# A change to a kernel

A Trainium2 kernel in raw Bass. Each change is traced through the code before it is run; then its result is given, and at the end why.

## The inputs

From the reference program:

~~~python
D_MODEL = 1024
BATCH = 1
SEQ = 1024
DEPTH = 1
MIX_WIDTH = 512
N_BRANCH = 4
MLA_HEADS = 8
QK_NOPE = 64
QK_ROPE = 32
V_HEAD = 64
Q_LORA = 384
KV_LORA = 256
ROPE_THETA = 10000.0
Q_BLOCK = 128
POOL_WINDOWS = (2, 4, 8, 16)
POOL_GROUP = MIX_WIDTH // 4
SSD_HEADS = 8
SSD_HEADDIM = 64
SSD_GROUPS = 2
SSD_STATE = 64
SSD_CHUNK = 128
CONV_WIDTH = 4
SSD_XBC = SSD_HEADS * SSD_HEADDIM + 2 * SSD_GROUPS * SSD_STATE
LRU_BLOCKS = 8
LRU_BLOCK = MIX_WIDTH // LRU_BLOCKS
LRU_C = 8.0
D_FF = 4 * D_MODEL
PLE_DIM = 256
EPS = 1e-6
SPLIT_SIZES = (Q_LORA, KV_LORA, QK_ROPE,
               MIX_WIDTH,
               MIX_WIDTH, SSD_XBC, SSD_HEADS,
               MIX_WIDTH, MIX_WIDTH,
               N_BRANCH * D_MODEL)
IN_COLS = sum(SPLIT_SIZES)
GRID_W = 64
CTX_LEN = 256
CHUNK = 64
GLA_HEADS = 4
GLA_DK = 64
GLA_DV = 128
GLA_GATE_RANK = 16
GLA_GATE_TAU = 16.0
RET_HEADS = 4
RET_DK = 128
RET_DV = 128
RET_GAMMA_EXP0 = 5
ROPE_BASE = 10000.0
N_EXPERTS = 16
EXPERT_FF = 1408
def setup_inputs(seed=0):
    out = dict(first_inputs(seed))
    for name, value in second_inputs(seed + 1).items():
        if name != "x":
            out[name + "_2"] = value
    return out
def setup_inputs(seed=0):
    import zlib
    import numpy as np
    out = dict(_drawn_inputs(seed))
    spreads = {}
    factors = {'q_norm': 8.0,
     'kv_norm': 8.0,
     'ssd_conv_b': 7.222,
     'lru_conv_b': 3.253,
     'lru_b_a': 64.0,
     'lru_b_i': 64.0,
     'g_ple': 7.845,
     'norm1_w_2': 4.745,
     'gla_gate_b_2': 5.283,
     'gla_norm_w_2': 8.0,
     'ret_norm_w_2': 8.0,
     'norm2_w_2': 6.914}
    for name, (base, spread) in spreads.items():
        noise = np.random.default_rng([zlib.crc32(name.encode()), seed]).standard_normal(out[name].shape)
        drawn = base * np.exp(spread * noise) if base else spread * noise
        out[name] = jnp.asarray(drawn.astype(out[name].dtype))
    for name, factor in factors.items():
        out[name] = (out[name] * factor).astype(out[name].dtype)
    return out
~~~

## The kernel

This version passes the check below. Parts that the changes do not touch are left out, as marked.

~~~python
from contextlib import ExitStack
import numpy as np
import concourse.bass as bass
from concourse import mybir
F32 = mybir.dt.float32
F32R = mybir.dt.float32r
I32 = mybir.dt.int32
U32 = mybir.dt.uint32
ALU = mybir.AluOpType
AF = mybir.ActivationFunctionType
AX = mybir.AxisListType
EPS = 1e-6
T = 1024
# ... lines 14 to 20 left out
def offsets(table):
    out, at = {}, 0
# ... lines 23 to 31 left out
        self.at, self.holder, self.strict = {}, {}, False
# ... lines 33 to 36 left out
    def bank(self, b, *event):
        was = self.holder.get(b, ("none",))
        self.holder[b] = event
        return self(*was)
class Sem:
    def __init__(self, count, sem, by):
        self.count, self.sem, self.by, self.n, self.total = count, sem, by, 0, by
    def up(self, *event):
        self.n += self.by
        if event:
            self.count.at[event] = (self.sem, self.n)
        return self.sem, self.by
# ... lines 49 to 55 left out
    def wait_ge(self, sem, value):
        return self
    def then_inc(self, sem, by):
        return self
# ... lines 60 to 67 left out
        self.gen, self.at, self.u = gen, at, 0
    def fill(self, n, *point, least=0):
        for _ in range(n):
# ... lines 71 to 73 left out
        self.at[point] = self.u
# ... lines 75 to 77 left out
        self.at[point] = 10 ** 6
# ... lines 79 to 81 left out
        self.at[point] = self.u
class Follow:
    def __init__(self, gen, at):
        self.gen, self.at, self.u = gen, at, 0
# ... lines 86 to 90 left out
def program(nc, I, out):
    ctx = ExitStack()
    on = Count()
# ... lines 94 to 100 left out
    def sb(name, n, dt=F32, c=ctx, p=128):
        base[name] = nc.sbuf_base
        return c.enter_context(nc.sbuf_tensor(name, [p, n], dt))[:, :]
    def scratch(name, shape):
        return nc.dram_tensor(name, shape, F32, kind="Internal").ap()
# ... lines 106 to 119 left out
    bank = [ctx.enter_context(nc.psum_tensor(f"bank{i}", [128, 512], F32))[:, :] for i in range(8)]
# ... lines 121 to 127 left out
    def half(h):
        return slice(h * 512, h * 512 + 512)
# ... lines 130 to 134 left out
    WH, WL = sb("WH", 2048, F32R), sb("WL", 2048, F32R)
    WR = sb("WR", 3 * 1024)
    stg = sb("stg", 2048)
    res = sb("res", 8 * T)
    aq2 = sb("aq2", 2 * T)
    acq, ac2 = aq2[:, 0:T], aq2[:, T:2 * T]
    md = sb("md", 96)
    mod = md.rearrange("p (m s) -> p m s", s=2)
    cs_ = sb("cs_", 24)
    cf = sb("cf", 16)
    sb("XH_pad", 8, c=c1)
    XH, XL = sb("XH", 8 * T, F32R, c1), sb("XL", 8 * T, F32R, c1)
    first = on.first = sem("first").sem
    def xc(j):
        return res[:, j * T:(j + 1) * T]
    def xs(size, hi=None, lo=None, off=0):
        hi, lo = (XH, XL) if hi is None else (hi, lo)
        return lambda k, a, b: (hi[:, off + k * size + a:off + k * size + b], lo[:, off + k * size + a:off + k * size + b])
    tiles = [(I["w_in"][m], 8) for m in range(60)]
    tiles += [(I["w_branch"][m], 4) for m in range(32)] + [(I["w_out"][m], 8) for m in range(8)]
# ... lines 155 to 161 stand in the diff
    N_OUT, N_FF, N_PLE, N_OUT2 = 92, 100, 196, N_IN2 + 29
    NT = len(tiles)
    w_raw = [dma_sem(f"w_raw{i}") for i in range(3)]
    w_hi, w_lo, w_used = sem("w_hi"), sem("w_lo"), sem("w_used")
    def w_load(e, n):
        if n >= NT:
            return
        src, K = tiles[n]
        if n >= 3:
            e.wait_ge(*on("w_lo", n - 3))
        e.dma_start(WR[:, n % 3 * 1024:n % 3 * 1024 + K * 128], src).then_inc(*w_raw[n % 3].up("w_raw", n))
    def w_split_hi(e, n):
        if n >= NT:
            return
        m = tiles[n][1] * 128
        raw, hi = WR[:, n % 3 * 1024:n % 3 * 1024 + m], WH[:, n % 2 * 1024:n % 2 * 1024 + m]
        if n >= 2:
            e.wait_ge(*on("w_used", n - 2))
        e.wait_ge(*on("w_raw", n))
        e.activation(hi, raw, AF.Copy).then_inc(*w_hi.up("w_hi", n))
    def w_split_lo(e, n):
        if n >= NT:
            return
        m = tiles[n][1] * 128
        raw, hi = WR[:, n % 3 * 1024:n % 3 * 1024 + m], WH[:, n % 2 * 1024:n % 2 * 1024 + m]
        e.wait_ge(*on("w_hi", n))
        e.tensor_tensor(WL[:, n % 2 * 1024:n % 2 * 1024 + m], raw, hi.bitcast(F32), ALU.subtract).then_inc(
            *w_lo.up("w_lo", n))
    def gemm_steps(e, n, x, a, b, bk, last, at_k=None):
        K, j = tiles[n][1], n % 2 * 1024
        e.wait_ge(*on("w_lo", n))
        for k in range(K):
            whi, wlo = (w[:, j + k * 128:j + k * 128 + 128] for w in (WH, WL))
            xhi, xlo = x(k, a, b)
# ... lines 196 to 202 left out
        mm.then_inc(*w_used.up("gemm", n, a))
        if last:
            on.at["w_used", n] = on.at["gemm", n, a]
    def gemm(*args):
        for _ in gemm_steps(*args):
            pass
# ... lines 209 to 214 left out
    def rstd_act(e, r, D, n, banks, key):
# ... lines 216 to 218 left out
        for h in range(0, n, 512):
            b, m = banks[h // 512], min(512, n - h)
            e.wait_ge(*on(*key, "sum", h // 512))
            e.activation(r[:, h:h + m], bank[b][:, 0:m], AF.Ln, scale=1.0 / D, bias=cn("eps")).then_inc(
                *act_norm.up(*key, "mean", h // 512))
        for h in range(0, n, 512):
            m = min(512, n - h)
            e.wait_ge(*on(*key, "mean", h // 512))
            e.activation(r[:, h:h + m], r[:, h:h + m], AF.Exp, scale=-0.5).then_inc(
# ... lines 228 to 240 left out
    def first_sp(e):
        e.dma_start(par, I["par"]).then_inc(*d_par.up())
        e.dma_start(con, I["con"][:, 0:NCON1]).then_inc(*d_par.up("par"))
        for j in range(4):
            e.dma_start(res[:, 2 * j * T:(2 * j + 2) * T].rearrange("p (a t) -> p a t", a=2),
                        I["xT"][2 * j:2 * j + 2].rearrange("a p t -> p a t")).then_inc(*d_x[j].up("x", j))
        for n in range(3):
            w_load(e, n)
    def first_pe(e):
        e.wait_ge(*on("par"))
        e.wait_ge(*on("a0.sum", 7))
        rstd_pe(e, acq, T, (0, 1), ("a0",))
    def first_act(e):
        for j in range(8):
            e.wait_ge(*on("x", j // 2))
            if j > 2:
                e.wait_ge(*on("a0.sum", j - 2))
# ... lines 258 to 263 left out
        for h in range(2):
            for j in range(8):
                e.wait_ge(*on("a0.x", h, j))
                o = j * T + h * 512
                e.activation(XH[:, o:o + 512], xc(j)[:, half(h)], AF.Copy).then_inc(*a0_act.up("a0.hi", h, j))
        e.wait_ge(*on("par"))
        e.activation(cf, pr("cc", 0, 16), AF.Tanh, scale=0.5).then_inc(*a0_act.up("a0.cf"))
    def first_dve(e):
        for j in range(1, 8):
# ... lines 273 to 275 left out
            e.tensor_tensor(acq, acq, sq[:, j % 2 * T:j % 2 * T + T], ALU.add).then_inc(*a0_dve.up("a0.sum", j))
# ... lines 277 to 318 left out
    def inproj_act(e):
        for m in range(60):
            for h in range(2):
                if h == 0 or m >= 28:
                    e.wait_ge(*on("gemm", m, h * 512))
# ... lines 324 to 330 left out
    def inproj_dve(e):
        for m in range(60):
            for h in range(2):
                if h == 1 and m < 28:
                    e.wait_ge(*on("gemm", m, 512))
# ... lines 336 to 392 left out
    def attention_sp(e, st):
        join(e, "first")
        e.dma_start(posr[0:1, :], I["positions"]).then_inc(*d_mla[2].up("mla.pos_in"))
        e.dma_start(uqr, I["w_uq"][:, 1536:3072]).then_inc(*d_mla[0].up("mla.uqr"))
        e.dma_start(vw, I["w_ukv"][:, 1024:2048]).then_inc(*d_mla[1].up("mla.vw"))
        e.dma_start(uq, I["w_uq"][:, 0:1536]).then_inc(*d_mla[3].up())
        e.dma_start(ukv, I["w_ukv"][:, 0:1024]).then_inc(*d_mla[3].up("mla.uq"))
# ... lines 400 to 415 left out
    def attention_pe(e, st):
# ... lines 417 to 423 left out
        for s, key in enumerate(("q", "kv")):
            e.wait_ge(*on("mla.sum", s))
# ... lines 426 to 514 left out
    def attention_act(e, st):
# ... lines 516 to 518 left out
        e.activation(cosT, tB, AF.Sin, scale=0.5).then_inc(*mla_act.up("mla.trig"))
# ... lines 520 to 531 left out
        for tc in range(8):
            e.wait_ge(*on("mla.vp", tc))
            e.activation(vN[:, tc * 512:tc * 512 + 512], bank[B_S[tc % 2][0]][:, :], AF.Copy).then_inc(
# ... lines 535 to 537 left out
        for a in range(2):
            e.activation(k_[a][64:96, :], kr[64:96, :], AF.Copy).then_inc(*mla_act.up())
        attention_proj_act(e, 0, 1)
        st.upto("mla.proj", 0)
        for i in range(4):
            attention_exp_act(e, i, 0)
            attention_exp_act(e, i, 1)
            for u in range(16):
# ... lines 546 to 550 left out
                for k0 in range(0, qb + 1, 4):
# ... lines 552 to 555 left out
                    e.activation(PT[:, a * 2048:a * 2048 + 2048].rearrange("p (k q) -> p k q", k=8)[
                                     :, k0:k0 + kn, ql * 128:ql * 128 + 128],
                                 bank[B_T][:, 0:kn * 128].rearrange("p (k q) -> p k q", q=128), AF.Copy).then_inc(
# ... lines 559 to 565 left out
    def attention_proj_act(e, i, n):
        dst = (q_, k_)[n]
        for h in range(2):
            b = B_S[n][h]
            e.wait_ge(*on("mla.proj", i, n, h))
            e.activation(dst[0][0:64, half(h)], bank[b][0:64, :], AF.Copy).then_inc(*mla_act.up())
            e.activation(dst[1][0:64, half(h)], bank[b][64:128, :], AF.Copy).then_inc(
# ... lines 573 to 578 left out
        for a in range(2):
            hh = 2 * i + a
            e.activation(q_[a][64:96, :], rp[32 * (hh % 4):32 * (hh % 4) + 32, hh // 4 * T:(hh // 4 + 1) * T],
                         AF.Copy).then_inc(*mla_act.up())
    def attention_exp_act(e, i, u):
# ... lines 584 to 590 left out
        for h, k, m in spans((qb + 1) * 128):
            e.activation(Pm[:, u % 2 * T + h:u % 2 * T + h + m], bank[B_S[u % 2][k]][:, 0:m], AF.Exp,
                         bias=mst[:, c4 + 2:c4 + 3], scale=SC, accum_out=mst[:, c4 + 3 + k:c4 + 4 + k]).then_inc(
# ... lines 594 to 596 left out
        V = mla_dve
# ... lines 598 to 664 left out
        for _ in steps:
            pass
    def attention_scale_dve(e, i, u):
        V = mla_dve
# ... lines 669 to 685 left out
        V = mla_dve
# ... lines 687 to 703 left out
        e.activation(t1, t1, AF.Exp, scale=-1.0).then_inc(*A.up(*key, "exp"))
# ... lines 705 to 729 left out
        for _ in log1p_steps(*args):
# ... lines 731 to 802 left out
    def ssd_pe_(e, st):
# ... lines 804 to 847 left out
        for p_ in range(4):
# ... lines 849 to 856 left out
            for i in range(2):
                e.wait_ge(*on("ssd.L", 2 * p_ + i))
# ... lines 859 to 891 left out
        V = ssd_dve
# ... lines 893 to 906 left out
    def ssd_act_(e, st):
        A = ssd_act
# ... lines 909 to 916 left out
        for n, j in enumerate(CONV):
            e.wait_ge(*on("ssd.conv", n))
            e.activation(Eb, xb[:, j * T:(j + 1) * T], AF.Tanh).then_inc(*A.up("ssd.tanh", n))
            st.upto("ssd.conv", n)
        for cc in range(8):
            e.wait_ge(*on("ssd.bmT", cc))
            e.activation(bmN[:, cc * 128:cc * 128 + 128], bank[6 + cc % 2][:, 0:128], AF.Copy).then_inc(
# ... lines 924 to 940 left out
        for j in range(4):
            e.wait_ge(*on("ssd.z_in", j))
            e.wait_ge(*(on("ssd.z", j - 1) if j else on("ssd.skip", 3, 1)))
            e.activation(Lb[:, 0:T], CB[:, j % 2 * T:j % 2 * T + T], AF.Tanh, scale=0.5).then_inc(*A.up("ssd.zt", j))
# ... lines 945 to 961 left out
    def ssd_dve_(e, st):
        V = ssd_dve
# ... lines 964 to 974 left out
        for n, j in enumerate(CONV):
# ... lines 976 to 979 left out
            e.wait_ge(*on("ssd.tanh", n))
# ... lines 981 to 1031 left out
    def ssd_pre_dve(e, h):
        V = ssd_dve
# ... lines 1034 to 1048 left out
        e.tensor_tensor(Lh, Lh, CB[:, g * T:(g + 1) * T], ALU.mult).then_inc(*V.up("ssd.L", h))
# ... lines 1050 to 1084 left out
    def lru_pe_(e, st):
        e.wait_ge(*on("lru.w"))
        for j in range(4):
            st.fill(18, "lru.gate", j)
            e.wait_ge(*on("lru.conv", j))
            for s in range(2):
                for k in range(2):
                    b = B_S[s][k]
                    e.wait_ge(*on.bank(b, "lru.tanh", j, s, k))
# ... lines 1094 to 1100 left out
    def lru_act_(e, st):
        A = lru_act
# ... lines 1103 to 1106 left out
        for j in range(4):
            st.upto("lru.gate", j)
            for s, dst in enumerate((lt1, lt2)):
                for k in range(2):
# ... lines 1111 to 1113 left out
                    e.activation(dst[:, half(k)], bank[B_S[s][k]][:, :], AF.Tanh, scale=0.5,
                                 bias=hb[:, 4 * s + j:4 * s + j + 1]).then_inc(*A.up("lru.tanh", j, s, k))
            e.wait_ge(*on("lru.la", j))
            e.activation(tj(av, j), lt1, AF.Exp).then_inc(*A.up())
            e.activation(tj(mv, j), lt1, AF.Tanh, scale=-1.0).then_inc(*A.up("lru.am", j))
# ... lines 1119 to 1123 left out
        for j in range(4):
# ... lines 1125 to 1129 left out
            e.activation(lt1, lt1, AF.Tanh, scale=0.7978845608028654).then_inc(*A.up("lru.gt", j))
        st.upto("lru", "end")
    def lru_dve_(e, st):
        V = lru_dve
# ... lines 1134 to 1144 left out
        for j in range(4):
# ... lines 1146 to 1150 left out
            e.wait_ge(*on("lru.tanh", j, 1, 1))
# ... lines 1152 to 1187 left out
    def pool_first_sp(e):
        e.dma_start(wp, I["w_pool"]).then_inc(*d_pl[2].up("pl.w"))
# ... lines 1190 to 1213 left out
    def pool_act(e, st):
        for g in range(4):
            st.upto("pool", g)
            for k in range(2):
# ... lines 1218 to 1220 left out
                e.activation(tj(yo, g % 2)[:, half(k)], bank[B_S[g % 2][k]][:, :], AF.Copy,
                             scale=pr("pool_scale", g)).then_inc(*pl_act.up("pl.y", g, k))
    def pool_dve(e, st):
        V = pl_dve
# ... lines 1225 to 1236 left out
            d = ptmp[:, n * 1040:(n + 1) * 1040]
            e.wait_ge(*V.now)
            e.tensor_tensor(d[:, 16:32], cur[:, 16:32], cn("icnt", 16 * g, 16 * g + 16), ALU.mult).then_inc(*V.up())
            e.wait_ge(*V.now)
            e.tensor_tensor(d[:, 16:32], d[:, 16:32], rw[:, 16:32], ALU.subtract).then_inc(*V.up())
            e.scalar_tensor_tensor(d[:, 32:], cur[:, 32:], 1.0 / (2 << g), rw[:, 32:], ALU.mult, ALU.subtract).then_inc(
                *V.up("pl.d", g))
    c2 = ExitStack()
    yr, gr, mrg = sb("yr", 4 * T, c=c2), sb("gr", 3 * T, c=c2), sb("mrg", 8 * T, c=c2)
    c2.close()
    c2 = ExitStack()
    YH, YL = sb("YH", 8 * T, F32R, c2), sb("YL", 8 * T, F32R, c2)
    c2.close()
# ... lines 1250 to 1256 stand in the diff
    pl2_act, pl2_dve, pl2_pool = sem("act_ple"), sem("dve_ple"), sem("pool_ple")
    d_gate = [dma_sem(f"gate{i}") for i in range(3)]
    d_yin = [dma_sem(f"y_in{i}") for i in range(4)]
    d_xin = [dma_sem(f"x_in{i}") for i in range(2)]
    d_ada = [dma_sem(f"ada{i}") for i in range(2)]
    d_p = dma_sem("p_in")
    def q_slot(i):
        return stg[:, i % 4 * 512:i % 4 * 512 + 512]
    def f_slot(i):
        return stg[:, i % 2 * 512:i % 2 * 512 + 512]
    rN = stg[:, T:2 * T]
    def y_ready(e, b):
        for s in ((d_y[0],), d_yp, (d_y[2],), (d_y[3],))[b]:
# ... lines 1270 to 1278 left out
    def branch_sp(e):
# ... lines 1280 to 1294 left out
        for m in range(8):
            for h in range(2):
                if m:
                    e.wait_ge(*on("wo.ev", m - 1, h))
                e.dma_start(ac2[:, half(h)], I["xT"][m][:, half(h)]).then_inc(*d_xin[h].up("wo.x", m, h))
# ... lines 1300 to 1305 left out
    def branch_pe(e):
        for n in range(32):
            b, m = divmod(n, 8)
            off = b % 2 * 4 * T
            for h in range(2):
                bk = (2 * n + h) % 8
                e.wait_ge(*on.bank(bk, "br.ev", n, h))
                gemm(e, 60 + n, xs(T, off=off), h * 512, h * 512 + 512, bk, h == 1,
                     (lambda k: e.wait_ge(*on("br.ylo", 4 * b + k))) if m + h == 0 else None)
        for m in range(8):
            for h in range(2):
                bk = (2 * m + h) % 8
                e.wait_ge(*on.bank(bk, "wo.ev", m, h))
                gemm(e, N_OUT + m, xs(T), h * 512, h * 512 + 512, bk, h == 1,
                     (lambda k: e.wait_ge(*on("wo.lo", h, k))) if m == 0 else None)
    def branch_y_act(e, b, j):
# ... lines 1322 to 1324 left out
        if b > 1:
            e.wait_ge(*on("w_used", 60 + 8 * (b - 2) + 7))
        e.activation(XH[:, o:o + T], tj(yr, n % 4), AF.Copy).then_inc(*br_act.up("br.yhi", n))
    def branch_act(e):
# ... lines 1329 to 1338 left out
        for h in range(2):
            for j in range(8):
                o = j * T + h * 512
                e.wait_ge(*on("br.acc", 24 + j, h))
                e.wait_ge(*on("w_used", 91))
                e.activation(XH[:, o:o + 512], mrg[:, o:o + 512], AF.Copy).then_inc(*br_act.up("wo.hi", h, j))
# ... lines 1345 to 1350 left out
    def next_hi(e, A, key, nxt, gain, m, h):
        o = m * T + h * 512
        e.wait_ge(*on(key + ".res", m, h))
        e.activation(YH[:, o:o + 512], xc(m)[:, half(h)], AF.Copy, scale=pr(gain, m)).then_inc(*A.up(nxt + ".hi", h, m))
# ... lines 1355 to 1359 left out
    def sum_sq_act(e, A, key, m, h):
        q = 2 * m + h
        e.wait_ge(*on(key + ".res", m, h))
        if m:
            if q >= 6:
                e.wait_ge(*on(key + ".q_free", q - 4))
            e.activation(q_slot(q), xc(m)[:, half(h)], AF.Square).then_inc(*A.up(key + ".sq", m, h))
        else:
            e.activation(acq[:, half(h)], xc(m)[:, half(h)], AF.Square).then_inc(*A.up(key + ".sq", m, h))
    def branch_dve(e):
        V = br_dve
# ... lines 1371 to 1380 left out
        for n in range(32):
# ... lines 1382 to 1386 left out
            for h in range(2):
                bk = (2 * n + h) % 8
                dst = mrg[:, m * T + h * 512:m * T + h * 512 + 512]
                e.wait_ge(*on("gemm", 60 + n, h * 512))
                e.wait_ge(*on("br.g", n))
                e.scalar_tensor_tensor(g_[:, half(h)] if b else dst, g_[:, half(h)], 1.0, bank[bk][:, :], ALU.add,
                                       ALU.mult).then_inc(*V.up("br.ev", n, h))
# ... lines 1394 to 1406 left out
        for m in range(8):
            for h in range(2):
                e.wait_ge(*on("gemm", N_OUT + m, h * 512))
                e.wait_ge(*on("wo.x", m, h))
                e.scalar_tensor_tensor(xc(m)[:, half(h)], bank[(2 * m + h) % 8][:, :], 0.5, ac2[:, half(h)],
                                       ALU.mult, ALU.add).then_inc(*V.up("wo.ev", m, h))
# ... lines 1413 to 1418 left out
    def sum_sq_dve(e, V, key, m, h, lag=1):
        q = 2 * m + h - lag
        if 2 <= q < 16:
            e.wait_ge(*on(key + ".sq", q // 2, q % 2))
            a = acq[:, half(q % 2)]
            e.tensor_tensor(a, a, q_slot(q), ALU.add).then_inc(*V.up(key + ".q_free", q))
# ... lines 1425 to 1436 left out
    def norm_pe(e, key):
        e.wait_ge(*on(key[0] + ".sum"))
        rstd_pe(e, acq, T, (6, 7), (key[1],))
# ... lines 1440 to 1443 left out
    NORM_FF, NORM_PLE = ("wo", "ff"), ("ff", "ple")
# ... lines 1445 to 1457 left out
    def ada_load(e, m, i):
        if m:
            e.wait_ge(*on("ada.ev", m - 1, i))
        e.dma_start((ac2, acq)[i], I["w_ada"][m]).then_inc(*d_ada[i].up("ada", m, i))
    def ff_pe_(e):
        for t, (f, two, m) in enumerate(FF):
            if t == 1:
                for i in range(2):
                    for h in range(2):
                        e.wait_ge(*on("ada.diag", i))
                        e.wait_ge(*on.bank(4 + 2 * i + h, "ada.ev", 47, i))
# ... lines 1469 to 1476 left out
            for h in range(2):
                bk = (2 * t + h) % 4
                e.wait_ge(*on.bank(bk, "ff.ev", t, h))
# ... lines 1480 to 1483 left out
    def ff_act_(e):
        A = ff_act
        rstd_act(e, rN, 1024, T, (6, 7), ("ff",))
        def hi(i):
# ... lines 1488 to 1490 left out
            if f >= 2 and i % 8 == 0:
                e.wait_ge(*on("w_used", N_FF + FF.index((f - 2, 1, 7))))
            e.activation(XH[:, o:o + 512], f_slot(i), AF.Copy).then_inc(*A.up("ff.fhi", i))
        for t, (f, two, m) in enumerate(FF):
            for h in range(2):
                if not two:
                    i = f * 8 + 2 * m + h
                    e.wait_ge(*on("ff.ev", t, h))
# ... lines 1499 to 1504 left out
    def ff_dve_(e):
        V = ff_dve
# ... lines 1507 to 1512 left out
        for t, (f, two, m) in enumerate(FF):
            if t == 0:
                e.wait_ge(*on("a0.cv"))
                e.wait_ge(*on("ff", "sum", 1))
# ... lines 1517 to 1521 left out
            if a is not None:
                for i in range(2):
                    raw, to = (ac2, acq)[i], mod[:, a, i:i + 1]
                    e.wait_ge(*on("ada", a, i))
                    for h in range(2):
# ... lines 1527 to 1529 left out
                        e.tensor_tensor_reduce(raw[:, half(h)], raw[:, half(h)], bank[4 + 2 * i + h][:, :], 1.0,
                                               to if h else pr("b_ada", a), ALU.mult, ALU.add, to).then_inc(
                            *V.up("ada.ev", a, i))
            for h in range(2):
                if not two:
                    i = f * 8 + 2 * m + h
                    e.wait_ge(*on("gemm", N_FF + t, h * 512))
# ... lines 1537 to 1539 left out
                    e.scalar_tensor_tensor(f_slot(i), bank[(2 * t + h) % 4][:, :], 0.0, rN[:, half(h)], ALU.max,
                                           ALU.mult).then_inc(*V.up("ff.ev", t, h))
# ... lines 1542 to 1545 left out
                else:
                    rs = xc(m)[:, half(h)]
                    e.wait_ge(*on("gemm", N_FF + t, h * 512))
                    e.tensor_tensor(rs, rs, bank[(2 * t + h) % 4][:, :], ALU.add).then_inc(*V.up("ff.ev", t, h))
                    if f == 7:
                        on.at["ff.res", m, h] = V.now
                        sum_sq_dve(e, V, "ff", m, h)
                        next_lo(e, V, "ple", "g_ple", m, h)
        sum_sq_dve(e, V, "ff", 8, 0)
        e.wait_ge(*V.now)
        for q in range(2):
            e.scalar_tensor_tensor(cs_[:, q * 8:q * 8 + 8], mod[:, 8:16, q], 1.0, pr("norm1", 0, 8), ALU.add,
                                   ALU.mult).then_inc(*V.up("cs"))
    def ff_pool_(e):
        for t in range(96):
            w_split_lo(e, N_FF + t + 2)
# ... lines 1562 to 1581 stand in the diff
        join(e, "ff")
# ... lines 1583 to 1593 stand in the diff
                if m:
                    if i > 2:
                        e.wait_ge(*on("ple.add", i - 1, 0))
                    e.activation(zs[:, half(0)], xc(m)[:, half(h)], AF.Square).then_inc(*A.up("ple.sq", i, 0))
                    if i > 2:
                        e.wait_ge(*on("ple.add", i - 1, 1))
                    e.activation(zs[:, half(1)], xc(m)[:, half(h)], AF.Square, scale=pr("g_final", m)).then_inc(
                        *A.up("ple.sq", i, 1))
                else:
# ... lines 1603 to 1609 stand in the diff
            e.wait_ge(*on("ple.phi", h))
            e.tensor_tensor(PL[:, half(h)], pT[:, half(h)], PH[:, half(h)].bitcast(F32), ALU.subtract).then_inc(
                *V.up("ple.plo", h))
        def add(i):
            if i >= 2:
                for k, a in enumerate((acq, ac2)):
# ... lines 1616 to 1643 stand in the diff
    con2[0] = sb("con2", NCON - NCON1, c=c1)
    XH2, XL2 = sb("XH2", 8 * S, F32R, cX), sb("XL2", 8 * S, F32R, cX)
    hb_, cx = sb("hb_", 2 * T, c=c2), sb("cx", 8 * 256, c=c2)
    rc_, rr_, gc = sb("rc_", 768, c=c2), sb("rr_", T, c=c2), sb("gc", 8, c=c2)
    c2.close()
    f_pe, f_act, f_dve = sem("pe_fin"), sem("act_fin"), sem("dve_fin")
    d_con2, d_cx = dma_sem("con2"), dma_sem("cx")
    d_v = [dma_sem(f"v_out{i}") for i in range(2)]
    d_xb = [dma_sem(f"xb_out{i}") for i in range(4)]
    in2_at = {}
    i2_act, i2_dve = sem("act_in2"), sem("dve_in2")
    SEG = [[(0, 512), (512, 1024)] + ([(1024, 1280)] if m < 7 or 13 <= m < 21 else []) for m in order2]
    IN2_UNITS = [(n, k) for n in range(29) for k in range(len(SEG[n]))]
# ... lines 1657 to 1659 left out
    def upto_v(*ms):
        return sum(len(s) for s in SEG[:1 + max(1, *(order2.index(m) for m in ms))])
    def in2_pe(e):
        for u, (n, s) in enumerate(IN2_UNITS):
# ... lines 1664 to 1668 left out
            for _ in gemm_steps(e, N_IN2 + n, xs(S, XH2, XL2), a, b, in2_bank(n, s), s == len(SEG[n]) - 1, at_k):
                yield u
            yield u + 1
    def in2_act(e):
        for n, s in IN2_UNITS:
            a, b = SEG[n][s]
            if s != 1:
                e.wait_ge(*on("gemm", N_IN2 + n, a))
                if n >= 2:
                    e.wait_ge(*on("v", order2[n - 2]))
                e.activation(stg2[:, n % 2 * S + a:n % 2 * S + b], bank[in2_bank(n, s)][:, 0:b - a], AF.Copy).then_inc(
# ... lines 1680 to 1683 left out
    def in2_dve(e):
        for n, s in IN2_UNITS:
            a, b = SEG[n][s]
            if s == 1:
                e.wait_ge(*on("gemm", N_IN2 + n, a))
# ... lines 1689 to 1708 left out
    def fin_sp(e, st):
        join(e, "ple")
        e.dma_start(con2[0], I["con"][:, NCON1:]).then_inc(*d_con2.up("con2"))
        e.dma_start(cx, I["ctxT"]).then_inc(*d_cx.up("cx"))
# ... lines 1713 to 1722 left out
    def fin_pe(e, st):
        e.wait_ge(*on("ple.sum"))
# ... lines 1725 to 1731 left out
        e.wait_ge(*on("cx.sum"))
# ... lines 1733 to 1739 left out
    def fin_act(e, st):
        A = f_act
# ... lines 1742 to 1744 left out
        for h in range(2):
            e.wait_ge(*on("fin", "sum", h))
            e.activation(acq[:, half(h)], bank[6 + h][:, :], AF.Ln, scale=1.0 / 1024, bias=cn("eps")).then_inc(
# ... lines 1748 to 1751 left out
        for h in range(2):
            e.wait_ge(*on("fin.ln", h))
            e.activation(rr_[:, half(h)], rr_[:, half(h)], AF.Exp, scale=-0.5).then_inc(*A.up("fin.rstd2", h))
        for i in range(16):
# ... lines 1756 to 1764 left out
            if i in (13, 14):
                e.wait_ge(*on("fin", "mean", i - 13))
                e.activation(acq[:, half(i - 13)], acq[:, half(i - 13)], AF.Exp, scale=-0.5).then_inc(
# ... lines 1768 to 1771 left out
        for j in range(8):
            st.upto("cx", j)
            e.wait_ge(*on("cx.x", j))
            e.activation(XH2[:, j * S + T:j * S + S], cx[:, j * 256:(j + 1) * 256], AF.Copy).then_inc(*A.up("cx.hi", j))
        for j in range(8):
            st.upto("xb", j)
    def fin_dve(e, st):
        V = f_dve
# ... lines 1780 to 1813 left out
        e.tensor_tensor(rc_[:, 0:256], rc_[:, 0:256], stg2[:, 1024:1280], ALU.add).then_inc(*V.up("cx.sum"))
# ... lines 1815 to 1851 left out
    def gla_sp(e, st):
# ... lines 1853 to 1855 left out
        e.dma_start(ggw[0:32, :], I["gla_gw"]).then_inc(*d_gla[0].up("gla.w"))
# ... lines 1857 to 1920 left out
    def turn_act(e, A, dst, key):
        for c0, n in G10:
            e.wait_ge(*on(*key, "T", c0))
            e.activation(dst[:, c0 * 128:(c0 + n) * 128], bank[6 + c0 // 4 % 2][:, 0:n * 128], AF.Copy).then_inc(
# ... lines 1925 to 2011 left out
    def gla_act_(e, st):
        A = gla_act
        join(e, "fin")
        for rc in range(2):
# ... lines 2016 to 2021 left out
            for a in range(2):
                for c0, n in G10:
                    e.wait_ge(*on("gla.vT", rc, a, c0))
                    e.activation(gvN.rearrange("p (c x) -> p c x", c=10)[:, c0:c0 + n, a * 128:a * 128 + 128],
                                 v3(bank[6 + c0 // 4 % 2][:, 0:n * 128]), AF.Copy).then_inc(*A.up("gla.vN", rc, a, c0))
            for q in (2, 3):
                st.upto("gla.v", rc, q)
            for d in range(2):
# ... lines 2030 to 2039 left out
                e.activation(gke, gke, AF.Exp, scale=-1.0).then_inc(*A.up())
# ... lines 2041 to 2046 left out
                e.activation(gke, gke, AF.Exp, scale=-1.0).then_inc(*A.up("gla.kexp", rc, d))
# ... lines 2048 to 2051 left out
                for c0, n in G10:
                    e.wait_ge(*on("gla.keT", rc, d, c0))
                    e.activation(gkeN[:, c0 * 128:(c0 + n) * 128], bank[6 + c0 // 4 % 2][:, 0:n * 128],
                                 AF.Copy).then_inc(*A.up("gla.keN", rc, d, c0))
# ... lines 2056 to 2062 left out
                e.activation(gkp, gkp, AF.Exp, scale=-1.0).then_inc(*A.up("gla.kpexp", rc, d))
# ... lines 2064 to 2070 left out
            for a in range(2):
# ... lines 2072 to 2080 left out
                e.activation(gqe, gz[a], AF.Tanh, scale=0.5).then_inc(*A.up("gla.gt", h))
                st.upto("gla.out", h)
    def gla_dve_(e, st):
        V = gla_dve
# ... lines 2085 to 2348 left out
        A = ret_act
# ... lines 2350 to 2377 left out
    def ret_tables_act(e, h):
# ... lines 2379 to 2384 left out
        for d, pos in enumerate(("posf", "posb")):
            e.activation(Dm[:, 256 + d * 128:384 + d * 128], cn(pos), AF.Exp,
                         scale=lg[:, 4 * d + h:4 * d + h + 1]).then_inc(*ret_act.up("ret.pos", h, d))
# ... lines 2388 to 2395 left out
    def ret_k_act(e, h):
        keN = rmem[h % 2]["keN"]
        e.wait_ge(*on("ret.lcs"))
        for c0, n in G10:
            e.wait_ge(*on("ret.kT", h, "T", c0))
            b = bank[ret_turn_bank(h, c0)]
            for d in range(2):
# ... lines 2403 to 2406 left out
                else:
                    for i in range(2):
                        e.activation(keN[d][:, (8 + i) * 128:(9 + i) * 128], b[:, i * 128:i * 128 + 128], AF.Identity,
                                     scale=far if i == d else near).then_inc(*ret_act.up("ret.kT", h, "N", c0))
# ... lines 2411 to 2433 left out
        V, M = ret_dve, rmem[h % 2]
# ... lines 2435 to 2443 left out
        V = ret_dve
# ... lines 2445 to 2520 left out
        V, Ss = ret_dve, rmem[h % 2]["Ss"]
# ... lines 2522 to 2543 left out
        V, M = ret_dve, rmem[h % 2]
# ... lines 2545 to 2550 left out
    c1, c2 = ExitStack(), ExitStack()
# ... lines 2552 to 2604 left out
    def out2_pe(e):
# ... lines 2606 to 2609 left out
        for m in range(8):
            for h in range(2):
                bk = (2 * m + h) % 8
# ... lines 2613 to 2652 left out
    def out2_act(e):
        A = o2_act
# ... lines 2655 to 2672 left out
        e.activation(rs8, rs8, AF.Exp, scale=-0.5).then_inc(*A.up("out2.r8"))
# ... lines 2674 to 2676 left out
        for s in range(2):
            if s:
                for j in range(8):
                    e.wait_ge(*on("out2.x", j))
                    e.activation(tj(h2, j), tj(h2, j), AF.Identity, bias=mod[:, 24 + j, 0:1],
                                 scale=cs_[:, 16 + j:17 + j]).then_inc(*A.up("out2.h", j))
# ... lines 2683 to 2690 left out
    def out2_dve(e):
        V = o2_dve
# ... lines 2693 to 2714 left out
        for m in range(8):
            for h in range(2):
# ... lines 2717 to 2719 left out
                e.scalar_tensor_tensor(rs, bank[(2 * m + h) % 8][:, :], mod[:, 16 + m, 0:1], rs, ALU.mult,
                                       ALU.add).then_inc(*V.up("out2.ev", m, h))
# ... lines 2722 to 2724 left out
        e.wait_ge(*on("w_lo", NT - 1))
# ... lines 2726 to 2796 left out
    def e_hi(e, n):
# ... lines 2798 to 2800 left out
        e.activation(eh(n), ER[n % NR], AF.Copy).then_inc(*x_act.up("e.hi", n))
# ... lines 2802 to 2811 left out
    def experts_sp(e):
# ... lines 2813 to 2816 left out
        e.dma_start(fnw, I["fnorm"].broadcast_to([128, 1024])).then_inc(*d_fnw.up("fnw"))
# ... lines 2818 to 2846 left out
        lo = EL[n % NR]
# ... lines 2848 to 2860 left out
        lo = EL[n % NR]
# ... lines 2862 to 2895 left out
    def turn_x_act(e, x):
        for q in range(2):
# ... lines 2898 to 2901 left out
            e.activation(XEH[:, o:o + 512], bank[6 + q][:, :], AF.Copy).then_inc(*x_act.up("x.hi", x, q))
    def turn_h_act(e, x, q):
# ... lines 2904 to 2907 left out
        e.activation(HH[:, cols], bank[4 + q % 2][:, 0:n], AF.Copy).then_inc(*x_act.up("h.hi", x, q))
    def experts_act(e):
        A = x_act
# ... lines 2911 to 2917 left out
        for n, (x, kind, q) in enumerate(pieces):
# ... lines 2919 to 2924 left out
            if kind == 1:
# ... lines 2926 to 2928 left out
                e.activation(hN[:, q * QW:q * QW + QW], bank[2 * (q % 2)][:, 0:QW], AF.Tanh, scale=0.5).then_inc(
# ... lines 2930 to 2932 left out
        for g in range(2):
# ... lines 2934 to 2942 left out
            e.activation(s4, s4, AF.Ln, scale=1.0 / 1024, bias=cn("eps")).then_inc(*A.up())
            e.wait_ge(*A.now)
            e.activation(s4, s4, AF.Exp, scale=-0.5).then_inc(*A.up("f.rstd", g))
# ... lines 2946 to 2964 left out
        V = x_dve
# ... lines 2966 to 3094 left out
        for _ in inproj_pool(e):
# ... lines 3096 to 3099 left out
        for _ in in2_pool(e):
# ... lines 3101 to 3128 left out
    on.holder = {}
    on.strict = True
    block = ctx.enter_context(nc.Block())
    @block.tensor
    def _(e):
        pe_program(e)
    @block.scalar
    def _(e):
        act_program(e)
    @block.vector
    def _(e):
        dve_program(e)
    @block.gpsimd
    def _(e):
        pool_program(e)
    @block.sync
    def _(e):
# ... lines 3146 to 3150 left out
def layout(x, **A):
    L = {}
    f = np.float32
    ar = np.arange
    L["xT"] = np.ascontiguousarray(x[0].T.reshape(8, 128, 1024))
# ... lines 3156 to 3164 left out
    tile = lambda w: np.ascontiguousarray(
        w.reshape(w.shape[0] // 128, 128, w.shape[1] // 128, 128).transpose(2, 1, 0, 3)).reshape(
            w.shape[1] // 128, 128, -1)
    L["w_in"] = tile(w)
    uq = A["w_uq"][0].reshape(384, 8, 96)
    uq = np.concatenate([uq[:, :, :64].reshape(384, 512), uq[:, :, 64:].reshape(384, 256),
                         uq[:, :, 64:][:, :, sw].reshape(384, 256)], 1)
    L["w_uq"] = np.ascontiguousarray(tile(uq).transpose(1, 0, 2)).reshape(128, 8 * 384)
    ukv = A["w_ukv"][0].reshape(256, 8, 128)
    kn = tile(np.ascontiguousarray(ukv[:, :, :64]).reshape(256, 512)).transpose(1, 0, 2).reshape(128, 1024)
    vv = np.ascontiguousarray(ukv[:, :, 64:]).reshape(2, 128, 512).transpose(1, 0, 2).reshape(128, 1024)
    L["w_ukv"] = np.concatenate([kn, vv], 1)
    wl = np.zeros((2, 4, 128, 128), f)
    for s, n in enumerate(("lru_w_a", "lru_w_i")):
        for b in range(8):
            o = (b % 2) * 64
            wl[s, b // 2, o:o + 64, o:o + 64] = A[n][0, b]
    L["w_lru"] = np.ascontiguousarray(wl.reshape(8, 128, 128).transpose(1, 0, 2)).reshape(128, 1024)
    L["w_branch"] = np.concatenate([tile(A["w_branch"][0, b]) for b in range(4)])
    L["w_out"] = tile(A["w_out"][0])
# ... lines 3185 to 3191 stand in the diff
    L["ctxT"] = np.ascontiguousarray(A["ctx_2"][0].T.reshape(8, 128, 256).transpose(1, 0, 2)).reshape(128, 2048)
    w2 = A["w_in_2"][0]
    L["w_in2"] = tile(np.concatenate([w2[:, 1024:1056], np.zeros((1024, 96), f), w2[:, 256:512], w2[:, 512:1024],
                                      w2[:, 0:256], w2[:, 1056:1568], w2[:, 2080:2592], w2[:, 2592:3104],
                                      w2[:, 1568:2080], w2[:, 3104:3616]], 1))
    gw = np.zeros((32, 2, 256), f)
    for d in range(2):
        gw[16 * d:16 * d + 16, d] = A["gla_gate_w_2"][0, d]
    L["gla_gw"] = gw.reshape(32, 512)
    L["w_out2"] = tile(A["w_out_2"][0])
    L["w_router"] = np.ascontiguousarray(A["w_router_2"][0].reshape(8, 128, 16).transpose(1, 0, 2)).reshape(128, 128)
    row = np.broadcast_to(ar(16)[:, None], (16, 64)).reshape(-1).astype(f)
    cl = np.broadcast_to(ar(64)[None], (16, 64)).reshape(-1).astype(f)
    iv = (f(10000.0) ** (-ar(32, dtype=f) / f(32))).astype(f)
    ang = np.concatenate([iv[:, None] * row[None], iv[:, None] * cl[None]], 0).astype(f)
    L["rope2"] = np.stack([np.concatenate([np.cos(ang)] * 2), np.concatenate([-np.sin(ang), np.sin(ang)])]).astype(f)
    def cut(w, widths, K):
        w = w.reshape(16, K, 128, -1)
        out, at = [], 0
        for n in widths:
            out.append(w[:, :, :, at:at + n].transpose(0, 2, 1, 3).reshape(16, 128, K * n))
            at += n
        return np.concatenate(out, 2)
    L["wg"] = cut(A["w_exp_gate_2"][0], (352,) * 4, 8)
    L["wu"] = cut(A["w_exp_up_2"][0], (352,) * 4, 8)
    L["wd"] = cut(A["w_exp_down_2"][0], (256,) * 4, 11)
    L["w_pool"] = np.ascontiguousarray(A["w_pool"][0].transpose(1, 0, 2)).reshape(128, 512)
    L["positions"] = A["positions"]
# ... lines 3220 to 3223 left out
    col = lambda v: v.reshape(-1, 128).T
# ... lines 3225 to 3278 left out
def kernel(**inputs):
# ... lines 3280 to 3283 left out
    L = layout(**{k: _np.asarray(v) for k, v in inputs.items()})
    nc = _bacc.Bacc("TRN2", target_bir_lowering=False, num_devices=1)
    arrays, I = {}, {}
    for name, a in L.items():
        a = _np.ascontiguousarray(a)
        arrays[f"in_{name}_dram"] = a
        I[name] = nc.dram_tensor(f"in_{name}_dram", a.shape, _mybir.dt.from_np(a.dtype), kind="ExternalInput").ap()
# ... lines 3291 to 3294 left out
~~~

## The check

Each version is built for the chip and then run in the instruction-level simulator with its race detector on. The run must end, and the outputs must be finite and agree with the reference within bounds. A version can fail by a data race, a semaphore race, a deadlock, NaN or inf, wrong values, a read of memory that it has not written, or a refusal by the build. The simulator fills memory that was never written with NaN and refuses most reads of bytes that still belong to an earlier tile.

## Change 1, to the kernel above

~~~diff
--- before.py
+++ after.py
@@ -155,7 +155,8 @@
     for f in range(9):
         tiles += [(I["w_ff1"][4 * f + j], 8) for j in range(4)] if f < 8 else []
         tiles += [(I["w_ff2"][8 * (f - 1) + m], 4) for m in range(8)] if f else []
-    tiles += [x_ for m in range(8) for x_ in ((I["w_ple_gate"][m], 8), (I["w_ple"][m], 2))]
+    PLE = [(0, 0), (1, 0), (0, 1), (0, 2), (0, 3), (1, 1), (0, 4), (0, 5), (0, 6), (0, 7)]
+    tiles += [(I["w_ple" if two else "w_ple_gate"][m], 8) for two, m in PLE]
     order2 = [7, 9, 10, 11, 1, 3, 4, 0, 8, 2, 5, 6, 12, 13, 14, 17, 18, 21, 22, 15, 16, 19, 20, 23, 24, *range(25, 29)]
     N_IN2 = len(tiles)
     tiles += [(I["w_in2"][m], 8) for m in order2] + [(I["w_out2"][m], 8) for m in range(8)]
@@ -1250,7 +1251,7 @@
     c1.close()
     c2 = ExitStack()
     PH, PL, pT = sb("PH", 2 * T, F32R, c2), sb("PL", 2 * T, F32R, c2), sb("pT", 2 * T, c=c2)
-    zs = sb("zs", T, c=c2)
+    zs, pw = sb("zs", T, c=c2), sb("pw", 8 * T, c=c2)
     c2.close()
     br_act, br_dve, br_pool = sem("act_branch"), sem("dve_branch"), sem("pool_branch")
     ff_pe, ff_act, ff_dve, ff_pool = sem("pe_ff"), sem("act_ff"), sem("dve_ff"), sem("pool_ff")
@@ -1562,20 +1563,39 @@
     def ple_sp(e):
         join(e, "ff")
         e.dma_start(pT, I["pT"]).then_inc(*d_p.up("pT"))
-        for t in range(16):
+        for t in range(len(PLE)):
             w_load(e, N_PLE + t + 3)
+    def ple_bank(t, i):
+        return (sum(8 if two else 2 for two, _ in PLE[:t]) + i) % 8
     def ple_pe(e):
-        for m in range(8):
-            for two in range(2):
-                if two and m == 0:
-                    e.wait_ge(*on("ple.plo", 3))
-                for h in range(2):
-                    bk = (4 * m + 2 * two + h) % 8
-                    e.wait_ge(*on.bank(bk, "ple.ev", m, two, h))
-                    gemm(e, N_PLE + 2 * m + two, xs(T, PH, PL) if two else xs(T, YH, YL), h * 512, h * 512 + 512, bk,
-                         h == 1, (lambda k: e.wait_ge(*on("ple.lo", h, k))) if m == 0 and not two else None)
-                    if m + two + h == 0:
-                        norm_pe(e, NORM_PLE)
+        for t, (two, m) in enumerate(PLE):
+            if two:
+                gemm_p(e, t, m)
+                continue
+            for h in range(2):
+                bk = ple_bank(t, h)
+                e.wait_ge(*on.bank(bk, "ple.ev", m, h))
+                gemm(e, N_PLE + t, xs(T, YH, YL), h * 512, h * 512 + 512, bk, h == 1,
+                     (lambda k: e.wait_ge(*on("ple.lo", h, k))) if m == 0 else None)
+                if m + h == 0:
+                    norm_pe(e, NORM_PLE)
+    def gemm_p(e, t, q):
+        n = N_PLE + t
+        e.wait_ge(*on("w_lo", n))
+        e.wait_ge(*on("ple.plo", 3))
+        for i in range(8):
+            m, h = 4 * q + i // 2, i % 2
+            bk = ple_bank(t, i)
+            e.wait_ge(*on.bank(bk, "ple.pw", m, h))
+            for k in range(2):
+                o = n % 2 * 1024 + (i // 2 * 2 + k) * 128
+                whi, wlo = WH[:, o:o + 128], WL[:, o:o + 128]
+                xhi, xlo = xs(T, PH, PL)(k, h * 512, h * 512 + 512)
+                e.matmul(bank[bk][:, :], whi, xhi, start=k == 0, stop=False)
+                e.matmul(bank[bk][:, :], whi, xlo, start=False, stop=False)
+                mm = e.matmul(bank[bk][:, :], wlo, xhi, start=False, stop=k == 1)
+            mm.then_inc(*w_used.up("ple.mm", m, h))
+        on.at["w_used", n] = on.at["ple.mm", m, h]
     def ple_act(e):
         A = pl2_act
         rstd_act(e, rN, 1024, T, (6, 7), ("ple",))
@@ -1583,11 +1603,19 @@
         e.wait_ge(*on("pT"))
         for h in range(4):
             e.activation(PH[:, half(h)], pT[:, half(h)], AF.Copy).then_inc(*A.up("ple.phi", h))
-        for m in range(8):
+        for t, (two, m) in enumerate(PLE):
+            if two:
+                for i in range(8):
+                    mp, h = 4 * m + i // 2, i % 2
+                    e.wait_ge(*on("ple.mm", mp, h))
+                    e.activation(pw[:, mp * T + h * 512:mp * T + h * 512 + 512], bank[ple_bank(t, i)][:, :], AF.Copy).then_inc(
+                        *A.up("ple.pw", mp, h))
+                w_split_hi(e, N_PLE + t + 2)
+                continue
             for h in range(2):
-                e.wait_ge(*on("ple.ev", m, 0, h))
+                e.wait_ge(*on("ple.ev", m, h))
                 e.activation(q_slot(h), q_slot(h), AF.Tanh, scale=0.5).then_inc(*A.up("ple.tanh", m, h))
-            w_split_hi(e, N_PLE + 2 * m + 2)
+            w_split_hi(e, N_PLE + t + 2)
             for h in range(2):
                 i = 2 * m + h
                 e.wait_ge(*on("ple.res", m, h))
@@ -1603,7 +1631,6 @@
                     e.activation(acq[:, half(h)], xc(m)[:, half(h)], AF.Square).then_inc(*A.up("ple.sq", i, 0))
                     e.activation(ac2[:, half(h)], xc(m)[:, half(h)], AF.Square, scale=pr("g_final", m)).then_inc(
                         *A.up("ple.sq", i, 1))
-            w_split_hi(e, N_PLE + 2 * m + 3)
     def ple_dve(e):
         V = pl2_dve
         for h in range(4):
@@ -1616,28 +1643,29 @@
                     e.wait_ge(*on("ple.sq", i, k))
                     e.tensor_tensor(a[:, half(i % 2)], a[:, half(i % 2)], zs[:, half(k)], ALU.add).then_inc(
                         *V.up("ple.add", i, k))
-        for m in range(8):
+        for t, (two, m) in enumerate(PLE):
+            if two:
+                continue
             for h in range(2):
                 q = q_slot(h)
-                e.wait_ge(*on("gemm", N_PLE + 2 * m, h * 512))
+                e.wait_ge(*on("gemm", N_PLE + t, h * 512))
                 e.wait_ge(*on("ple", "rstd", h))
                 if m:
                     e.wait_ge(*on("ple.res", m - 1, h))
-                e.tensor_tensor(q, bank[(4 * m + h) % 8][:, :], rN[:, half(h)], ALU.mult).then_inc(
-                    *V.up("ple.ev", m, 0, h))
+                e.tensor_tensor(q, bank[ple_bank(t, h)][:, :], rN[:, half(h)], ALU.mult).then_inc(*V.up("ple.ev", m, h))
             for h in range(2):
                 q, rs = q_slot(h), xc(m)[:, half(h)]
                 e.wait_ge(*on("ple.tanh", m, h))
-                e.wait_ge(*on("gemm", N_PLE + 2 * m + 1, h * 512))
-                e.scalar_tensor_tensor(q, q, 1.0, bank[(4 * m + 2 + h) % 8][:, :], ALU.add, ALU.mult).then_inc(
-                    *V.up("ple.ev", m, 1, h))
+                e.wait_ge(*on("ple.pw", m, h))
+                e.scalar_tensor_tensor(q, q, 1.0, pw[:, m * T + h * 512:m * T + h * 512 + 512], ALU.add, ALU.mult).then_inc(
+                    *V.up())
                 e.wait_ge(*V.now)
                 e.scalar_tensor_tensor(rs, q, 0.5, rs, ALU.mult, ALU.add).then_inc(*V.up("ple.res", m, h))
                 add(2 * m + h - 1)
         add(15)
         on.at["ple.sum",] = V.now
     def ple_pool(e):
-        for t in range(16):
+        for t in range(len(PLE)):
             w_split_lo(e, N_PLE + t + 2)
     c1, cX, c2 = ExitStack(), ExitStack(), ExitStack()
     stg2 = sb("stg2", 2 * S, c=c1)
@@ -3185,7 +3213,7 @@
     L["w_ff1"] = tile(A["w_ff1"][0])
     L["w_ff2"] = np.concatenate([tile(A["w_ff2"][0, q * 512:(q + 1) * 512]) for q in range(8)])
     L["w_ple_gate"] = tile(A["w_ple_gate"][0])
-    L["w_ple"] = tile(A["w_ple"][0])
+    L["w_ple"] = np.ascontiguousarray(tile(A["w_ple"][0]).reshape(2, 4, 128, 256).transpose(0, 2, 1, 3)).reshape(2, 128, 1024)
     L["pT"] = np.ascontiguousarray(A["p"][0, 0].T.reshape(2, 128, 1024).transpose(1, 0, 2)).reshape(128, 2048)
     L["w_ada"] = np.ascontiguousarray(A["w_ada_2"][0].T.reshape(48, 128, 1024))
     L["fnorm"] = np.ascontiguousarray(A["final_norm_w_2"][None])
~~~

### Trace

1. The hunks, in order.
   - Tile list: the 16 alternating gate/PLE tiles become ten. `PLE` is `[(0,0),(1,0),(0,1),(0,2),(0,3),(1,1),(0,4),(0,5),(0,6),(0,7)]`, and every tile is declared with K = 8.
   - SBUF: `pw`, 8*T fp32, is added beside `zs`.
   - `ple_sp`, `ple_pe`: ten loads, a new `ple_bank`, a new `gemm_p` with events `ple.mm` and `ple.pw`, and `ple.ev` without its `two` index.
   - `ple_act`: walks `PLE`, copies PSUM to `pw` on `two` tiles, and drops the second `w_split_hi`.
   - `ple_dve`: skips `two` tiles and reads `pw` instead of a bank.
   - `ple_pool`: ten splits.
   - `layout`: `w_ple` is repacked to (2, 128, 1024).

2. Tile numbering. The tiles before PLE number 60 + 32 + 8 = 100, then 8*4 + 8*8 = 96, so `N_PLE` = 196 still holds. `N_IN2 = len(tiles)` becomes 206 and `N_OUT2 = N_IN2 + 29` follows it. Loads in `ple_sp` run from 199 to 208, which is `N_IN2 + 2`. The old end was 196 + 18 = 214 with `N_IN2` = 212, the same offset. Splits by ScalarE and GpSimd run from 198 to 207 = `N_IN2 + 1`, also the old offset. The hand-over is intact.

3. Weight layout. `tile` gives (8, 128, 256) for the 256x1024 matrix. The reshape (2, 4, 128, 256), transpose (0, 2, 1, 3) and final reshape put block `i`, contraction part `k`, at column `i*256 + k*128`. `gemm_p` reads `o = n % 2 * 1024 + (i // 2 * 2 + k) * 128`. For i = 7, k = 1 that is 7*128 = 896 up to 1024, the last block of the slot. The values match, and K = 8 loads exactly 1024 columns.

4. Banks. Cumulative bases: t0 is 0, t1 is 2, t2 is 10, t3 is 12, t4 is 14, t5 is 16, t6 is 24, t9 is 30. So t0 uses banks 0 and 1; t1 uses 2 to 7 then 0 and 1; t2 uses 2 and 3; t5 uses 0 to 7; t9 uses 6 and 7. Does t1's i = 6 overwrite bank 0 while VectorE reads it? `e.wait_ge(*on.bank(bk, "ple.pw", m, h))` takes the previous holder, `("ple.ev", 0, 0)`, which VectorE raises on the read itself. For banks 6 and 7 the preceding user is `norm_pe`; whether `rstd_pe` registers them as holder stands in lines left out. Each `gemm_p` group opens with `start=k == 0` in a bank of its own, so no second group clears its bits.

5. Operands of `gemm_p`. `PH` and `PL` are complete after `on("ple.plo", 3)`, because VectorE raises that after the `ple.phi` waits. `whi` and `wlo` wait on `w_lo`. The tile's `w_used` is set to its last `ple.mm` increment, after all eight groups, so slot reuse is covered. ScalarE reading PSUM and writing fp32 SBUF is legal.

6. `pw` is 8*1024*4 = 32768 bytes per partition, which makes that group 60 KiB with `PH`, `PL`, `pT` (8 KiB each) and `zs` (4 KiB). The earlier `YH`/`YL` pair alone takes 64 KiB, so the growth itself is not out of scale. The exact base depends on omitted stack lines, and a total cannot be formed. Every half `[mp*T + h*512, +512)` is written by ScalarE before `ple.pw(mp, h)` is raised, and VectorE waits on that event. No unwritten read arises.

7. The ScalarE stream, by hand. It first does the norm and the four `PH` copies. Then at t = 0, `two` = 0, m = 0:
   - `e.wait_ge(*on("ple.ev", m, h))` and the tanh for h = 0, 1;
   - `w_split_hi(e, N_PLE + 0 + 2)`, which waits on `w_used` of 196;
   - the unchanged loop `i = 2 * m + h`, `e.wait_ge(*on("ple.res", m, h))`, beginning with `ple.res(0, 0)`;
   - then the m = 0 `else` branch with the squares into `acq` and `ac2`.

   Only after that does t = 1 begin, where `two` = 1 and ScalarE waits on `ple.mm` and raises `ple.pw(0..3, h)`.

8. The VectorE stream at t = 0. It waits on `gemm` of 196 and `ple.rstd`, then raises `ple.ev(0, 0)` and `ple.ev(0, 1)`. In the second loop it waits on `ple.tanh(0, 0)`, which ScalarE does raise, and then on `e.wait_ge(*on("ple.pw", m, h))` with (0, 0). Only past that does it form `q` and raise `ple.res(0, 0)`.

   Who raises `ple.pw(0, 0)`? Only the ScalarE copy at t = 1, i = 0. So ScalarE waits on `ple.res(0, 0)` from VectorE, and VectorE waits on `ple.pw(0, 0)` from ScalarE's own later instruction.

9. Can anything break this circle? The Trainium skill's PSUM page states that the ScalarE and VectorE queues are strict FIFO, so the t = 1 copy cannot pass the blocked t = 0 square. `ple.pw` has no other producer. The `ple.res` wait precedes any yield to t = 1, since `ple_act` is a plain function with no generator between the two trips. The semaphore values are no way round either: VectorE's counter must reach the value registered for `ple.res(0, 0)`, which comes after the instruction VectorE is held at.

   In the version before, VectorE took the PLE product directly from a PSUM bank written by TensorE. No ScalarE step lay between `ple.tanh` and `ple.res`, so the same wait was harmless there.

10. TensorE meanwhile. At t = 1 it fills banks 2 to 7, 0 and 1, with the bank waits for 0 and 1 met by `ple.ev(0, h)` and those for 6 and 7 by the norm. At t = 2 it needs bank 2, whose holder is `ple.pw(0, 0)`, and it stops too. The middle trip t = 5 would not show the problem in the same way: the `res` waits of m = 3 need `pw` of m = 3, which t = 1 would already have raised. The last trips, m = 4 to 7, follow t = 5. Only m = 0 stands before its own product.

11. Weighing. The cycle over `ple.res(0, 0)` and `ple.pw(0, 0)` is fixed by program order on two engines and occurs on every schedule. No build refusal shows in the printed lines, and no value or race fault is met before it. The forecast is that the run stops in the PLE stage, with ScalarE, VectorE and TensorE waiting on each other.

Verdict before the run: it deadlocks (chance of passing: 3 in 100).

### Result

The version deadlocked.

~~~text
DeadlockException: Deadlock detected!
simulate(): machine quiescent with 31 timeline(s) still parked — deadlock:
  core 0 I-22250: parked on SemWait { wait: SyncWait { sync_type: semaphore, id: 166, ant_name: Some("dve_ple"), wait_mode: sem_ge_imm, wait_value: Some(8), wait_reg: None }, receive_overhead_ns: 8 }
  core 0 I-27804: parked on SemWait { wait: SyncWait { sync_type: semaphore, id: 165, ant_name: Some("act_ple"), wait_mode: sem_ge_imm, wait_value: Some(11), wait_reg: None }, receive_overhead_ns: 7 }
[cut]
~~~

## Trying a fix

Steps 7 to 9 found it. "dve_ple" value 8 is `ple.res(0, 0)` (four `ple.plo`, two `ple.ev`, one unnamed, then it), awaited by ScalarE. "act_ple" value 11 is `ple.pw(0, 0)` (4 + 2 + 4 squares + 1), awaited by VectorE. The rest is cut.

~~~diff
--- before.py
+++ after.py
@@ -1611,10 +1611,11 @@
                     e.activation(pw[:, mp * T + h * 512:mp * T + h * 512 + 512], bank[ple_bank(t, i)][:, :], AF.Copy).then_inc(
                         *A.up("ple.pw", mp, h))
-                w_split_hi(e, N_PLE + t + 2)
+            else:
+                for h in range(2):
+                    e.wait_ge(*on("ple.ev", m, h))
+                    e.activation(q_slot(h), q_slot(h), AF.Tanh, scale=0.5).then_inc(*A.up("ple.tanh", m, h))
+            w_split_hi(e, N_PLE + t + 2)
+            if (two, m) in ((0, 0), (1, 1)):
                 continue
-            for h in range(2):
-                e.wait_ge(*on("ple.ev", m, h))
-                e.activation(q_slot(h), q_slot(h), AF.Tanh, scale=0.5).then_inc(*A.up("ple.tanh", m, h))
-            w_split_hi(e, N_PLE + t + 2)
             for h in range(2):
                 i = 2 * m + h
~~~

ScalarE now skips the m = 0 squares at t = 0 and does them at t = 1, after the `ple.pw` copies; `ple.pw(0, 0)` becomes value 7 and needs only TensorE. Trip t = 5 keeps skipping squares, and m = 4 to 7 follow their copies. Weight splits keep their order. Moving PLE tile 0 first would instead block on `ple.plo` before the norm. The remaining risk is `pw` overlapping live memory or omitted users of old event keys; the likely base in the old `XH`/`XL` area leaves 60 of 64 KiB used. Chance of passing: 88 in 100.

The patched version passed the check.

The run confirms the new order of the ScalarE stream in the simulator; the patched version was not run on a chip. The patch cures the fault and keeps every part of the change. The m = 0 squares of half h need only the copy that raises `ple.pw(0, h)` before them; the patch puts them after all eight copies of the trip, which is later than the fault requires. "needs only TensorE" is false: `gemm_p` also waits for VectorE's `ple.plo` and for `w_lo`. The base of `pw` was a guess at left-out lines.

## Why change 1 failed

The deciding rule is in the code: program order on both engines. The Trainium skill's PSUM page calls both queues strict FIFO, so a chip would hang too (not run). In the kernel before the change, VectorE read the product from TensorE's bank, so no ScalarE copy had to come before `ple.res`.

The trace in hindsight. The forecast before the run was right. Step 8 decided it by asking who raises `ple.pw(0, 0)`, after step 7 had set the `ple.res` wait before trip t = 1; step 9 closed the ways out. Those three steps hold.

Steps 4 and 6 left doubts on omitted lines: whether `rstd_pe` registers as holder of banks 6 and 7, and the SBUF total. The patched version keeps `ple_bank`, `gemm_p` and `pw` unchanged, so neither is a fault in this check; the pass does not show by which event banks 6 and 7 are guarded. Step 10's claim that TensorE also stops, at bank 2, fits the printed waits, but the uncut lines of the message do not name it.

To carry over. When a change puts a new copy by one engine between a producer and its consumer, look at what that engine already waits for from the consumer, and check on every trip that the copy is issued before any wait for an event that can be raised only after that copy is used. A wait for an event that the consumer raises without the copy, such as `ple.ev(0, h)` here, may stand before it.
